# A change to a kernel

A Trainium2 kernel in Tile. Each change is traced through the code before it is run; then its result is given, and at the end why.

## The inputs

From the reference program:

~~~python
D_MODEL = 1024
BATCH = 1
SEQ = 1024
DEPTH = 1
CHUNK = 64
N_PREV_CHUNKS = 8
BAND_CHUNKS = N_PREV_CHUNKS + 1
N_HEADS = 16
HEAD_DIM = 64
D_ATTN = N_HEADS * HEAD_DIM
D_CONV = D_MODEL
CONV_WIDTH = 3
MAX_REL = 256
D_FF = 4 * D_MODEL
N_BRANCHES = 2
EPS = 1e-6
NEG_INF = -1e30
kernel_name = "chunk_causal_hybrid_attn_shortconv_block"
_drawn_inputs = setup_inputs
def setup_inputs(seed: int = 0) -> dict:
    key = jax.random.key(seed)
    ks = jax.random.split(key, 20)
    f32 = jnp.float32
    d_in = 3 * D_ATTN + 3 * D_CONV
    return {
        "x": jax.random.normal(ks[0], (BATCH, SEQ, D_MODEL), f32),
        "norm1_g": 1.0 + 0.05 * jax.random.normal(ks[1], (D_MODEL,), f32),
        "w_in": jax.random.normal(ks[2], (D_MODEL, d_in), f32) * D_MODEL ** -0.5,
        "q_norm_g": 1.0 + 0.05 * jax.random.normal(ks[3], (HEAD_DIM,), f32),
        "k_norm_g": 1.0 + 0.05 * jax.random.normal(ks[4], (HEAD_DIM,), f32),
        "rel_bias": 0.5 * jax.random.normal(ks[5], (N_HEADS, 2 * MAX_REL + 1), f32),
        "conv_w": jax.random.normal(ks[6], (CONV_WIDTH, D_CONV), f32) * CONV_WIDTH ** -0.5,
        "conv_b": 0.02 * jax.random.normal(ks[7], (D_CONV,), f32),
        "w_attn_proj": jax.random.normal(ks[8], (D_ATTN, D_MODEL), f32) * D_ATTN ** -0.5,
        "w_conv_proj": jax.random.normal(ks[9], (D_CONV, D_MODEL), f32) * D_CONV ** -0.5,
        "w_gate": jax.random.normal(ks[10], (D_MODEL, N_BRANCHES * D_MODEL), f32) * D_MODEL ** -0.5,
        "b_gate": 0.02 * jax.random.normal(ks[11], (N_BRANCHES * D_MODEL,), f32),
        "w_out": jax.random.normal(ks[12], (D_MODEL, D_MODEL), f32) * D_MODEL ** -0.5,
        "norm2_g": 1.0 + 0.05 * jax.random.normal(ks[13], (D_MODEL,), f32),
        "w_up": jax.random.normal(ks[14], (D_MODEL, D_FF), f32) * D_MODEL ** -0.5,
        "w_down": jax.random.normal(ks[15], (D_FF, D_MODEL), f32) * D_FF ** -0.5,
    }
def setup_inputs(seed=0):
    import zlib
    import numpy as np
    out = dict(_drawn_inputs(seed))
    spreads = {}
    factors = {'q_norm_g': 8.0, 'k_norm_g': 8.0, 'conv_b': 5.523, 'b_gate': 8.0}
    for name, (base, spread) in spreads.items():
        noise = np.random.default_rng([zlib.crc32(name.encode()), seed]).standard_normal(out[name].shape)
        drawn = base * np.exp(spread * noise) if base else spread * noise
        out[name] = __import__('jax').numpy.asarray(drawn.astype(out[name].dtype))
    for name, factor in factors.items():
        out[name] = (out[name] * factor).astype(out[name].dtype)
    return out
~~~

## The kernel

This version passes the check below.

~~~python
from contextlib import ExitStack
import concourse.bass as bass
import concourse.tile as tile
from concourse import mybir
from concourse._compat import with_exitstack
from concourse.masks import make_identity
F32 = mybir.dt.float32
F32R = mybir.dt.float32r
AF = mybir.ActivationFunctionType
ALU = mybir.AluOpType
AX = mybir.AxisListType
PSUM = bass.MemoryType.PSUM
DRAM = bass.MemoryType.DRAM
P = 128
S = 1024
D = 1024
NH = 16
DH = 64
FF = 4096
NT = S // P
ND = D // P
HC = 512
EPS = 1e-6
NEG = -1e30
C_BG = 0
C_CW = 16
C_CB = 40
C_GQ = 48
C_GK = 49
C_G1 = 50
C_G2 = 58
NSV = 66
@with_exitstack
def block_kernel(ctx, tc, x, xt, wqkv, wcnv, wgate, wcp, wap, wout, wup, wdown,
                 biasw, svec, out):
    nc = tc.nc
    const = ctx.enter_context(tc.tile_pool(name="const", bufs=1))
    dram = ctx.enter_context(tc.tile_pool(name="dram", bufs=1, space=DRAM))
    sv = const.tile([P, NSV], F32, name="sv")
    nc.scalar.dma_start(sv[:], svec)
    ident = const.tile([P, P], F32, name="ident")
    make_identity(nc, ident)
    ones = const.tile([P, P], F32, name="ones")
    nc.gpsimd.memset(ones[:], 1.0)
    nhalf = const.tile([P, 8], F32, name="nhalf")
    nc.gpsimd.memset(nhalf[:], -0.5)
    gq8 = const.tile([P, 1], F32, name="gq8")
    nc.vector.tensor_scalar(gq8[:], sv[:, C_GQ:C_GQ + 1], DH ** -0.5, None, op0=ALU.mult)
    last = [None]
    def pin(ins):
        if last[0] is not None:
            tc.add_manual_dep(ins.ins, last[0].ins.name, mybir.DependencyInfo(
                mybir.DependencyClass.NoSync, mybir.DependencyReason.DATA), reason="order")
        last[0] = ins
    def matmul(ps, lhsT, rhs, start, stop, chain=False):
        pin(nc.tensor.matmul(ps, lhsT, rhs, start=start, stop=stop, skip_group_check=chain))
    def transpose(o, i):
        pin(nc.tensor.transpose(o, i, ident[:]))
    def split(hi, lo, src):
        return (nc.scalar.copy(hi, src),
                nc.vector.tensor_tensor(lo, src, hi.bitcast(F32), op=ALU.subtract))
    def gate(ins):
        tc.add_manual_dep(ins.ins, last[0].ins.name, mybir.DependencyInfo(
            mybir.DependencyClass.NoSync, mybir.DependencyReason.DATA), reason="order")
        return ins
    def fetch_w(src, shape, name, pool=None):
        raw = (pool or wp[0]).tile([P] + shape, F32, name=f"r_{name}",
                                   tag="xn" if pool else "raw", bufs=2 if pool else wp[2])
        nc.sync.dma_start(raw[:], src)
        return raw
    def split_w(raw, name, gated=False):
        w = wp[0].tile([P, 2] + list(raw.shape[1:]), F32R, name=f"w_{name}", tag="w", bufs=wp[1])
        ins = split(w[:, 0], w[:, 1], raw[:])
        if gated:
            for i in ins:
                gate(i)
        return w
    def load_w(src, shape, name):
        return split_w(fetch_w(src, shape, name), name)
    def load_t(src, name):
        return [load_w(src[u], [4, P], f"{name}_{u}") for u in range(2)]
    def rstd(y, t, v):
        nc.gpsimd.tensor_tensor(y, v, nhalf[:, :v.shape[1]], op=ALU.pow)
        nc.gpsimd.tensor_tensor(t, y, y, op=ALU.mult)
        nc.gpsimd.tensor_tensor(t, t, v, op=ALU.mult)
    turn = [0]
    def bank(name):
        pool, tag = banks[turn[0] % len(banks)]
        turn[0] += 1
        return pool.tile([P, HC], F32, name=name, tag=tag)
    def t_stages(src, mov, evac, name, order=None):
        st = {}
        def load():
            st["w"] = load_t(src, name)
        def mm(c, kt):
            def go():
                if kt == 0:
                    st[c] = bank(f"ps_{name}_{c}")
                w = st["w"][kt % 2]
                for n, (i, j) in enumerate(((0, 0), (1, 0), (0, 1))):
                    matmul(st[c][:], w[:, i, kt // 2, :], mov[c][:, j, kt, :],
                           kt == 0 and n == 0, kt == ND - 1 and n == 2)
                if kt == ND - 1:
                    evac(c, st[c])
            return go
        return load, [[mm(c, kt) for kt in range(ND)] for c in range(2)]
    hpool = ExitStack()
    apool = hpool.enter_context(tc.tile_pool(name="apool", bufs=2))
    hT = [apool.tile([P, 2, ND, HC], F32R, name=f"hT{c}", tag="act") for c in range(2)]
    rr = const.tile([P, 2, NT], F32, name="rr")
    rb = const.tile([P, S], F32, name="rb")
    const.tile([P, 368], F32, name="pad")
    psm = ExitStack()
    psmm = psm.enter_context(tc.tile_pool(name="psmm", bufs=2, space=PSUM))
    banks = [(psmm, "mm")] * 2
    att = ExitStack()
    aws = ExitStack()
    aw = aws.enter_context(tc.tile_pool(name="aw", bufs=2))
    a1 = att.enter_context(tc.tile_pool(name="a1", bufs=2))
    wp = (aw, 6, 2)
    attp = ExitStack()
    pst = attp.enter_context(tc.tile_pool(name="pst", bufs=3, space=PSUM))
    pss = attp.enter_context(tc.tile_pool(name="pss", bufs=1, space=PSUM))
    psv = attp.enter_context(tc.tile_pool(name="psv", bufs=1, space=PSUM))
    aoD = [dram.tile([P, S], F32, name=f"aoD{p}") for p in range(NH // 2)]
    gD = [dram.tile([P, S], F32, name=f"gD{t}") for t in range(16)]
    mcD = [dram.tile([P, S], F32, name=f"mcD{t}") for t in range(ND)]
    yD = [dram.tile([P, S], F32, name=f"yD{t}") for t in range(ND)]
    mD = [dram.tile([P, S], F32, name=f"mD{t}") for t in range(ND)]
    x2D = [dram.tile([P, S], F32, name=f"x2D{t}") for t in range(ND)]
    h2D = [dram.tile([P, S], F32, name=f"h2D{t}") for t in range(ND)]
    uD = [dram.tile([P, S], F32, name=f"uD{t}") for t in range(FF // P)]
    def row_load(pool, st, parts=1, then=None):
        xg = pool.tile([P, ND, P], F32, name=f"xt{st}", tag="xt", bufs=4)
        n = ND // parts
        for i in range(parts):
            nc.sync.dma_start(xg[:, i * n:(i + 1) * n], xt[st, :, i * n:(i + 1) * n])
            if then:
                then(i)
        return xg
    def row_cut(xg, st, parts=1, gated=False, then=None):
        so = (st % 4) * P
        h = hT[st // 4]
        n = ND // parts
        for i in range(parts):
            k = slice(i * n, (i + 1) * n)
            g = sv[:, C_G1 + i * n:C_G1 + (i + 1) * n].unsqueeze(2).to_broadcast([P, n, P])
            ins = (nc.vector.tensor_tensor(xg[:, k], xg[:, k], g, op=ALU.mult),)
            ins += split(h[:, 0, k, so:so + P], h[:, 1, k, so:so + P], xg[:, k])
            if gated:
                for j in ins:
                    gate(j)
            if then:
                then(i)
    def row_scale(pool, sts):
        n, a = len(sts), sts[0]
        w = pool.tile([P, 4, 4], F32, name=f"rw{a}", tag="rw")
        ss, v, y, t = (w[:, i, :n] for i in range(4))
        for st in sts:
            xn = pool.tile([P, D], F32, name=f"xn{st}", tag="xn")
            nc.sync.dma_start(xn[:], x[st * P:(st + 1) * P, :])
            nc.scalar.activation(xn[:], xn[:], AF.Square, accum_out=w[:, 0, st - a:st - a + 1])
        nc.gpsimd.tensor_scalar(v, ss, 1.0 / D, EPS, op0=ALU.mult, op1=ALU.add)
        nc.gpsimd.tensor_scalar(rr[:, 1, a:a + n], v, EPS, None, op0=ALU.mult)
        rstd(y, t, v)
        nc.gpsimd.tensor_scalar(t, t, -0.5, 1.5, op0=ALU.mult, op1=ALU.add)
        nc.gpsimd.tensor_tensor(rr[:, 0, a:a + n], y, t, op=ALU.mult)
    biast = {}
    def load_bias(p, h):
        if p >= NH // 2:
            return
        bt = biast[p, h] = a1.tile([P, 5 * P], F32, name=f"b{p}_{h}", tag="bias")
        nc.sync.dma_start(bt[:], biasw[2 * p + h])
        nc.gpsimd.memset(bt[0:64, 576:640], NEG)
        nc.gpsimd.memset(bt[64:128, 0:64], NEG)
    PA = [slice(0, DH), slice(DH, P)]
    class Pair:
        pass
    def qkv_stages(p):
        c = Pair()
        c.qq, c.k2, c.qn = [None] * 2, [None] * 2, [None] * 2
        c.raw, c.ws = [None] * 4, [None] * 4
        def fetch(u, pool=None):
            c.raw[u] = fetch_w(wqkv[p, u], [2, 384], f"q{p}_{u}", pool)
        def cut(u, gated=True):
            c.ws[u] = split_w(c.raw[u], f"q{p}_{u}", gated)
        def mm(st, dt):
            hf, s4 = st // 4, st % 4
            def go():
                if st == 0 and dt == 0:
                    c.vt = a1.tile([P, NT, 2, 2, DH], F32R, name=f"vt{p}", tag="vt")
                if s4 == 0 and dt == 0:
                    c.qn[hf] = a1.tile([P, 4, 2, P], F32, name=f"qn{p}_{hf}", tag="qn")
                if dt == 0:
                    c.ps = bank(f"psq{p}_{st}")
                def mms(kt, ps, first, end):
                    for i, j in ps:
                        matmul(c.ps[:, :384], hT[hf][:, i, kt, s4 * P:(s4 + 1) * P],
                               c.ws[kt // 2][:, j, kt % 2, :], first and (i, j) == (0, 0),
                               end and (i, j) == (1, 0))
                if p == 0 and st == 0:
                    mms(dt, ((0, 0), (0, 1)), dt == 0, False)
                    if dt == ND - 1:
                        for kt in range(ND):
                            mms(kt, ((1, 0),), False, kt == ND - 1)
                else:
                    mms(dt, ((0, 0), (0, 1), (1, 0)), dt == 0, dt == ND - 1)
                if dt == ND - 1:
                    evac(st, c.ps)
            return go
        def evac(st, ps):
            hf, s4 = st // 4, st % 4
            qk = ps[:, 0:256].rearrange("p (a b) -> p a b", a=4)
            sq = aw.tile([P, 4, DH], F32, name=f"sq{p}_{st}", tag="sq")
            n = 2 if p == 0 else 1
            b, m = st % n, st - st % n
            if b == 0:
                c.qw = a1.tile([P, 3, 4 * n], F32, name=f"qw{p}_{st}", tag=f"qw{n}")
            w = c.qw
            ss, v, y = (w[:, i, 4 * b:4 * b + 4] for i in range(3))
            nc.scalar.square(sq[:], qk)
            nc.vector.tensor_reduce(ss, sq[:], axis=AX.X, op=ALU.add)
            nc.gpsimd.tensor_scalar(v, ss, 1.0 / DH, rr[:, 1, st:st + 1], op0=ALU.mult, op1=ALU.add)
            if b == n - 1:
                va, ya, ta = (w[:, i, :] for i in (1, 2, 0))
                rstd(ya, ta, va)
                nc.gpsimd.tensor_scalar(ta, ta, -0.5, 1.5, op0=ALU.mult, op1=ALU.add)
                nc.gpsimd.tensor_tensor(ya, ya, ta, op=ALU.mult)
            pv = ps[:, 256:384].rearrange("p (h d) -> p h d", h=2)
            vh, vl = c.vt[:, st, :, 0, :], c.vt[:, st, :, 1, :]
            r = rr[:, 0, st:st + 1]
            def values():
                gate(nc.scalar.activation(vh, pv, AF.Copy, scale=r))
                gate(nc.vector.scalar_tensor_tensor(vl, pv, r, vh.bitcast(F32),
                                                    op0=ALU.mult, op1=ALU.subtract))
            def normed():
                gate(nc.vector.tensor_tensor(
                    c.qn[hf][:, s4].rearrange("p a (h d) -> p (a h) d", h=2),
                    qk, y.unsqueeze(2).to_broadcast([P, 4, DH]), op=ALU.mult))
            later(VN[0], values)
            later(QN[0] + 8 * (n - 1 - b), normed)
        def tr_q(hf):
            def go():
                tq = pst.tile([P, HC], F32, name=f"tq{p}_{hf}", tag="tp")
                for s4 in range(4):
                    transpose(tq[:, s4 * P:(s4 + 1) * P], c.qn[hf][:, s4, 0, :])
                hl = a1.tile([P, 2, HC], F32R, name=f"qh{p}_{hf}", tag="qh", bufs=1)
                nc.scalar.activation(hl[:, 0], tq[:], AF.Copy, scale=gq8[:])
                nc.vector.scalar_tensor_tensor(hl[:, 1], tq[:], gq8[:], hl[:, 0].bitcast(F32),
                                               op0=ALU.mult, op1=ALU.subtract)
                c.qq[hf] = [a1.tile([P, 2, HC], F32R, name=f"q{t}{p}_{hf}", tag=f"q{t}")
                            for t in range(2)]
                for t in range(2):
                    for h in range(2):
                        for o in range(2):
                            nc.sync.dma_start(c.qq[hf][t][PA[o], h, :].bitcast(F32),
                                              hl[PA[h], t].bitcast(F32))
            return go
        def tr_k(hf):
            def go():
                tk = pst.tile([P, HC], F32, name=f"tk{p}_{hf}", tag="tp")
                for s4 in range(4):
                    transpose(tk[:, s4 * P:(s4 + 1) * P], c.qn[hf][:, s4, 1, :])
                kh = a1.tile([P, 2, HC], F32R, name=f"kh{p}_{hf}", tag="kh", bufs=1)
                gk = sv[:, C_GK:C_GK + 1]
                nc.scalar.activation(kh[:, 0], tk[:], AF.Copy, scale=gk)
                nc.vector.scalar_tensor_tensor(kh[:, 1], tk[:], gk, kh[:, 0].bitcast(F32),
                                               op0=ALU.mult, op1=ALU.subtract)
                k2 = c.k2[hf] = a1.tile([P, 2, HC], F32R, name=f"k2{p}_{hf}", tag="k2", bufs=3)
                for h in range(2):
                    for t in range(2):
                        nc.sync.dma_start(k2[PA[t], h, :].bitcast(F32), kh[PA[h], t].bitcast(F32))
            return go
        tiles = [[mm(st, dt) for dt in range(ND)] for st in range(NT)]
        return c, fetch, cut, tiles, [[tr_q(hf), tr_k(hf)] for hf in range(2)]
    def skip():
        pass
    def unit_stages(p, c, m, h):
        lo = slice(h * DH, h * DH + DH)
        pr = {}
        def scores(b):
            i = 2 * m + b
            k0, k1 = P * max(0, i - 4), P * (i + 1)
            w = k1 - k0
            qo = (i % 4) * P
            def go():
                sc = pss.tile([P, 2 * HC], F32, name=f"s{p}_{h}_{i}", tag="s")
                for f in range(2):
                    a, e = max(k0, f * HC), min(k1, (f + 1) * HC)
                    if a < e:
                        o = f * HC
                        for t in range(2):
                            matmul(sc[:, a:e], c.qq[i // 4][t][:, h, qo:qo + P],
                                   c.k2[f][:, h, a - o:e - o], t == 0, t == 1)
                pt = a2.tile([P, 5 * P], F32, name=f"p{p}_{h}_{i}", tag="pr", bufs=4)
                sm = a2.tile([P, 3], F32, name=f"sm{p}_{h}_{i}", tag="sm", bufs=4)
                pw = pt[:, :w]
                nc.vector.tensor_tensor_reduce(pw, sc[:, k0:k1], biast[p, h][:, 5 * P - w:], -1.0,
                                               3e38, ALU.add, ALU.min, sm[:, 0:1])
                nc.scalar.activation(pw, pw, AF.Exp, bias=sm[:, 0:1], scale=-1.0,
                                     accum_out=sm[:, 1:2])
                nc.vector.reciprocal(sm[:, 2:3], sm[:, 1:2])
                nc.vector.tensor_scalar(pw, pw, sm[:, 2:3], None, op0=ALU.mult)
                pr[b] = (pt, k0)
                if i == NT - 1:
                    load_bias(p + 1, h)
            return go
        j0 = max(0, 2 * m - 4)
        items = [(j, (0, 1)) for j in range(max(0, 2 * m - 3), 2 * m + 1)]
        if 2 * m - 4 >= 0:
            items.append((2 * m - 4, (0,)))
        items.append((2 * m + 1, (1,)))
        groups, n = [[]], 0
        for it in items:
            if n + len(it[1]) > 4:
                groups.append([])
                n = 0
            groups[-1].append(it)
            n += len(it[1])
        st = {"n": 0}
        def tr(g):
            def go():
                tp = pst.tile([P, HC], F32, name=f"tp{p}_{h}_{m}_{g}", tag="tp")
                n = 0
                for j, bs in groups[g]:
                    for b in bs:
                        src, k0 = pr[b]
                        transpose(tp[:, n * P:(n + 1) * P], src[:, j * P - k0:(j + 1) * P - k0])
                        n += 1
                pt = st[g] = a2.tile([P, 2, HC], F32R, name=f"pt{p}_{h}_{m}_{g}", tag="pt", bufs=3)
                split(pt[:, 0, :n * P], pt[:, 1, :n * P], tp[:, :n * P])
            return go
        def pv(g):
            def go():
                if g == 0:
                    st["av"] = psv.tile([P, 2 * P], F32, name=f"av{p}_{h}_{m}", tag="av")
                av, n = st["av"], 0
                for j, bs in groups[g]:
                    for t in range(2):
                        matmul(av[:, bs[0] * P:(bs[-1] + 1) * P],
                               c.vt[:, j, h].rearrange("p t d -> p (t d)"),
                               st[g][:, t, n * P:(n + len(bs)) * P],
                               st["n"] == 0, st["n"] == 2 * len(items) - 1)
                        st["n"] += 1
                    n += len(bs)
                if g == len(groups) - 1:
                    if m % 2 == 0 and h == 0:
                        c.ao = a2.tile([P, 4 * P], F32, name=f"ao{p}_{m}", tag="ao")
                    tm = a2.tile([DH, 2 * P], F32, name=f"tm{p}_{h}_{m}", tag="tm", bufs=1)
                    nc.scalar.copy(tm[:], av[DH:P, :])
                    nc.vector.tensor_tensor(c.ao[lo, (m % 2) * 2 * P:(m % 2 + 1) * 2 * P],
                                            av[0:DH, :], tm[:], op=ALU.add)
                    if m % 2 and h:
                        nc.sync.dma_start(aoD[p][:, (m // 2) * HC:(m // 2 + 1) * HC], c.ao[:])
            return go
        k = len(groups)
        ts = [tr(g) for g in range(k)] + [skip] * (3 - k)
        vs = [pv(g) for g in range(k)] + [skip] * (3 - k)
        return [scores(0), scores(1)], ts, vs
    now = [0]
    due = {}
    def later(n, f):
        due.setdefault(now[0] + n, []).append(f)
    def step():
        now[0] += 1
        for f in due.pop(now[0], []):
            f()
    def weave(main, fill):
        done = 0
        for n, f in enumerate(main):
            f()
            upto = len(fill) * (n + 1) // len(main)
            for g in fill[done:upto]:
                g()
            done = upto
            step()
    def plan_weights(fetch, cut):
        for n, u, f in ((18, 0, fetch), (18, 1, fetch), (24, 0, cut), (32, 1, cut),
                        (38, 2, fetch), (38, 3, fetch), (60, 2, cut), (62, 3, cut)):
            later(n, lambda f=f, u=u: f(u))
    QN, VN = [7], [9]
    pairs = [qkv_stages(p) for p in range(NH // 2)]
    cur, fetch, cut, tiles, trs = pairs[0]
    with tc.tile_pool(name="ln1", bufs=2) as ln1:
        xs = {0: row_load(ln1, 0, 2, lambda i: [fetch(u, None if i else ln1)
                                                for u in (2 * i, 2 * i + 1)])}
        xs[1] = row_load(ln1, 1)
        row_cut(xs[0], 0, 2, False, lambda i: [cut(u, False) for u in (2 * i, 2 * i + 1)])
        row_scale(ln1, [0])
        row_cut(xs[1], 1)
        xs[2] = row_load(ln1, 2)
        row_scale(ln1, [1, 2])
        xs[3] = row_load(ln1, 3)
        plan_weights(*pairs[1][1:3])
        banks = [(psmm, "mm")] * 2 + [(pst, "tp")] * 3 + [(psmm, "mm")] * 2 + [(psv, "av")]
        for st in range(NT):
            for n, f in enumerate(tiles[st]):
                f()
                if n == 0:
                    if st + 4 < NT:
                        xs[st + 4] = row_load(ln1, st + 4)
                    if st in (1, 3, 5):
                        row_scale(ln1, list(range(st + 2, min(st + 4, NT))))
                if n == 1 and st + 2 < NT:
                    row_cut(xs[st + 2], st + 2, 1, True)
                step()
            if st == 2:
                for h in range(2):
                    load_bias(0, h)
            if st == 5:
                for f in trs[0]:
                    f()
        QN[0], VN[0] = 5, 1
        turn[0] = 0
        banks = [(psmm, "mm")] * 2
    dg = [None]
    def diag(st):
        def go():
            if st == 0:
                dg[0] = a1.tile([P, NT, P], F32, name="dg", tag="qh", bufs=1)
            gate(nc.vector.tensor_scalar(dg[0][:, st, :], ident[:], rr[:, 0, st:st + 1], None,
                                         op0=ALU.mult))
        return go
    def spread_rows(c):
        def go():
            ps = pst.tile([P, HC], F32, name=f"rb{c}", tag="tp")
            for s4 in range(4):
                matmul(ps[:, s4 * P:(s4 + 1) * P], ones[:], dg[0][:, 4 * c + s4, :], True, True)
            nc.scalar.copy(rb[:, c * HC:(c + 1) * HC], ps[:])
        return go
    att2 = ExitStack()
    a2 = att2.enter_context(tc.tile_pool(name="a2", bufs=2, side="right"))
    def gate_parts(t):
        def ev(c, ps):
            g = aw.tile([P, HC], F32, name=f"gp{t}_{c}", tag="sq", bufs=2)
            nc.vector.tensor_tensor(g[:], ps[:], rb[:, c * HC:(c + 1) * HC], op=ALU.mult)
            nc.sync.dma_start(gD[t][:, c * HC:(c + 1) * HC], g[:])
        return t_stages(wgate[t // 2, 2 * (t % 2):2 * (t % 2) + 2], hT, ev, f"g{t}")
    def gate_stages(t):
        load, halves = gate_parts(t)
        halves[0][0] = (lambda f: lambda: (load(), f()))(halves[0][0])
        return halves[0] + halves[1]
    prev = None
    NG = 5
    for p in range(NH // 2):
        nxt = None
        if p + 1 < NH // 2:
            nxt, fetch, cut, tiles, ntrs = pairs[p + 1]
            if p + 2 < NH // 2:
                plan_weights(*pairs[p + 2][1:3])
            fl = sum(tiles, [])
            fill = (fl[:10] + trs[1][:1] + fl[10:14] + trs[1][1:] + fl[14:42] + ntrs[0][:1]
                    + fl[42:46] + ntrs[0][1:] + fl[46:])
            if p == 0:
                for st in range(NT):
                    fill.insert(fill.index(fl[20 + st]), diag(st))
                for c in range(2):
                    fill.insert(fill.index(fl[31 + 3 * c]), spread_rows(c))
        else:
            gs = sum([gate_stages(t) for t in range(NG)], [])
            fill = gs[:10] + trs[1][:1] + gs[10:14] + trs[1][1:] + gs[14:]
            ntrs = None
        main = []
        for m in range(4):
            for h in range(2):
                u = unit_stages(p, cur, m, h)
                if prev is not None:
                    t, v = prev[1], prev[2]
                    main += [u[0][0], t[0], t[1], u[0][1], t[2], v[0], v[1], v[2]]
                else:
                    main += [u[0][0], skip, skip, u[0][1]] + [skip] * 4
                prev = u
        if nxt is None:
            t, v = prev[1], prev[2]
            main += [t[0], t[1], v[0], t[2], v[1], v[2]]
        weave(main, fill)
        cur, trs = nxt, ntrs
    att2.close()
    attp.close()
    att.close()
    psm.close()
    ps8 = ctx.enter_context(tc.tile_pool(name="ps8", bufs=8, space=PSUM))
    banks = [(ps8, "x")]
    class Work:
        def __init__(self, name, e, stg, tt, side="right"):
            self.n = (e, stg, tt)
            self.pool = ctx.enter_context(tc.tile_pool(name=name, bufs=1, side=side))
        def e(self, name):
            return self.pool.tile([P, HC], F32, name=name, tag="e", bufs=self.n[0])
        def stg(self, name):
            return self.pool.tile([P, S], F32, name=name, tag="stg", bufs=self.n[1])
        def tt(self, name):
            return self.pool.tile([P, HC], F32, name=name, tag="tt", bufs=self.n[2])
    bw = Work("bw", 4, 2, 3)
    wk = ctx.enter_context(tc.tile_pool(name="wk", bufs=1, side="right"))
    jss = ExitStack()
    jsr = jss.enter_context(tc.tile_pool(name="jsr", bufs=1, side="right"))
    PROD = {1: ("a11", 0), 2: ("a12", 1), 3: ("s4", 2), 4: ("a22", 6), 5: ("s1", 3),
            6: ("s2", 4), 7: ("s3", 5)}
    ORDER = (1, 2, 6, 7, 5, 4, 3)
    def etile(name):
        return bw.e(name)
    def slot(pool, j, name, fetch):
        b = []
        for r in range(2):
            src = bw.stg(f"b{name}{j}_{r}")
            fetch(src[:], 2 * j + r)
            b.append([src[:, cols(c)] for c in range(2)])
        o = pool[0].tile([P, 7, 2, HC], F32R, name=f"o{name}{j}", tag=pool[1])
        def put(i, x):
            split(o[:, i, 0, :], o[:, i, 1, :], x)
        def minus(i, x, y):
            t = bw.tt(f"t{name}{j}_{i}")
            nc.vector.tensor_tensor(t[:], x, y, op=ALU.subtract)
            put(i, t[:])
            return t[:]
        put(0, b[0][0])
        t1 = minus(3, b[0][1], b[0][0])
        put(1, b[1][0])
        t2 = minus(4, b[1][1], t1)
        put(2, b[1][1])
        minus(5, b[1][1], b[0][1])
        minus(6, b[1][0], t2)
        return o
    def from_dram(tiles, first=0):
        return lambda dst, kt: nc.sync.dma_start(dst, tiles[first + kt][:])
    def cols(c):
        return slice(c * HC, (c + 1) * HC)
    def weights(src, name):
        a = {}
        for n, k in enumerate(("a11", "a12", "a21", "a22")):
            a[k] = fetch_w(src[n], [4, P], f"{name}_{k}")
        w = {i: split_w(a[PROD[i][0]], f"{name}_{i}") for i in (1, 2)}
        for k, x, y, op in (("s1", "a21", "a22", ALU.add), ("s2", "s1", "a11", ALU.subtract),
                            ("s3", "a11", "a21", ALU.subtract), ("s4", "a12", "s2", ALU.subtract)):
            if k in ("s1", "s2"):
                a[k] = wk.tile([P, 4, P], F32, name=f"{name}_{k}", tag="ss", bufs=2)
            else:
                a[k] = a[{"s3": "a21", "s4": "a12"}[k]]
            nc.vector.tensor_tensor(a[k][:], a[x][:], a[y][:], op=op)
        for i in ORDER[2:]:
            w[i] = split_w(a[PROD[i][0]], f"{name}_{i}")
        return w
    def mms(ps, w, o, i, j, start, stop, chain):
        x = o[j]
        for n, (u, v) in enumerate(((0, 0), (1, 0), (0, 1))):
            matmul(ps[:], w[i][:, u, j, :], x[:, PROD[i][1], v, :], start and n == 0,
                   stop and n == 2, chain)
    def snap(ps, name):
        e = etile(name)
        nc.scalar.copy(e[:], ps[:])
        return e
    def product(src, o, name, ev, wide=None, w=None):
        w = w or weights(src, name)
        if not wide:
            a = bank(f"pa_{name}")
            def whole(ps, i, start, stop):
                for j in range(4):
                    mms(ps, w, o, i, j, start and j == 0, stop and j == 3, True)
            whole(a, 1, True, True)
            if ev.sums:
                ev.add(0, 0, a, True, False)
            else:
                s1 = snap(a, f"s1_{name}")
            c = bank(f"pc_{name}")
            whole(c, 2, True, True)
            if ev.sums:
                ev.add(0, 0, c, False, True)
            else:
                ev.put(0, 0, c, s1)
            whole(a, 6, False, True)
            if ev.sums:
                ev.add(1, 0, a, True, False)
            else:
                u2 = snap(a, f"u2_{name}")
            b = bank(f"pb_{name}")
            whole(b, 7, True, True)
            if ev.sums:
                ev.add(1, 1, b, True, False)
            else:
                s7 = snap(b, f"s7_{name}")
            whole(a, 5, False, True)
            if ev.sums:
                ev.add(1, 1, a, False, True)
            else:
                ev.put(1, 1, a, s7)
            whole(b, 4, False, True)
            if ev.sums:
                ev.add(1, 0, b, False, True)
            else:
                ev.put(1, 0, b, u2)
            whole(a, 3, False, True)
            if ev.sums:
                ev.add(0, 1, a, True, True)
            else:
                ev.put(0, 1, a, None)
            return
        ps = {}
        for n, j in enumerate(wide):
            for i in ORDER:
                if n == 0:
                    ps[i] = bank(f"p{i}_{name}")
                mms(ps[i], w, o, i, j, n == 0, n == 3, False)
        s1 = snap(ps[1], f"s1_{name}")
        u2, u4 = etile(f"u2_{name}"), etile(f"u4_{name}")
        nc.vector.tensor_tensor(u2[:], ps[6][:], s1[:], op=ALU.add)
        if ev.sums:
            ev.add(0, 0, ps[2], True, False)
            ev.add(0, 0, s1, False, True)
        else:
            ev.put(0, 0, ps[2], s1)
        nc.vector.tensor_tensor(u4[:], ps[5][:], u2[:], op=ALU.add)
        nc.vector.tensor_tensor(u2[:], ps[7][:], u2[:], op=ALU.add)
        if not ev.sums:
            v = etile(f"u5_{name}")
            nc.vector.tensor_tensor(v[:], ps[7][:], u4[:], op=ALU.add)
        for (r, cc), p, e in (((0, 1), 3, u4), ((1, 0), 4, u2)):
            if ev.sums:
                ev.add(r, cc, ps[p], True, False)
                ev.add(r, cc, e, False, True)
            else:
                ev.put(r, cc, ps[p], e)
        if ev.sums:
            ev.add(1, 1, ps[7], True, False)
            ev.add(1, 1, u4, False, True)
        else:
            ev.put(1, 1, None, v)
    class Put:
        sums = False
        def __init__(self, put):
            self.put = put
    class Add:
        sums = True
        def __init__(self, add):
            self.add = add
    def total(ps, e):
        if ps is None or e is None:
            return ps or e
        nc.vector.tensor_tensor(e[:], ps[:], e[:], op=ALU.add)
        return e
    def times(out, ps, e, x):
        v = total(ps, e)
        nc.vector.tensor_tensor(out, v[:], x, op=ALU.mult)
    def value(out, ps, e):
        if ps is None or e is None:
            nc.scalar.copy(out, (ps or e)[:])
        else:
            nc.vector.tensor_tensor(out, ps[:], e[:], op=ALU.add)
    def phase(jobs, o, leave, first, half=None, then=None):
        for n, (src, name, ev) in enumerate(jobs):
            product(src, o, name, ev, (0, 1, 2, 3) if n == 0 else
                    leave if n == len(jobs) - 1 else None, None if n else first)
            if n == half:
                then()
    def fetch_h(d, kt):
        nc.sync.dma_start(d.rearrange("p (s q) -> p s q", s=NT),
                          xt[:, :, kt, :].rearrange("s p q -> p s q"))
        nc.vector.scalar_tensor_tensor(d, d, sv[:, C_G1 + kt:C_G1 + kt + 1], rb[:],
                                       op0=ALU.mult, op1=ALU.mult)
    ho = [None] * 4
    ho[0] = slot((jsr, "js"), 0, "h", fetch_h)
    gst = {t: gate_parts(t) for t in range(NG, 8)}
    for t in range(NG, 8):
        gst[t][0]()
    wp = (wk, 7, 5)
    first = weights(wgate[4], "g4")
    for c in range(2):
        for t in range(NG, 8):
            for f in gst[t][1][c]:
                f()
        ho[c + 1] = slot((apool, "act"), c + 1, "h", fetch_h)
    aws.close()
    jls = ExitStack()
    jsl = jls.enter_context(tc.tile_pool(name="jsl", bufs=1))
    ho[3] = slot((jsl, "js"), 3, "h", fetch_h)
    def gate_job(i):
        def put(r, c, ps, e):
            g = total(ps, e)
            if g is ps:
                g = snap(ps, f"gp{i}_{r}{c}")
            nc.sync.dma_start(gD[2 * i + r][:, cols(c)], g[:])
        return wgate[i], f"g{i}", Put(put)
    cvs = ExitStack()
    cv = cvs.enter_context(tc.tile_pool(name="cv", bufs=1))
    def conv_jobs(i):
        st = {}
        def put_c(r, c, ps, e):
            if "u" not in st:
                st["u"] = cv.tile([P, 2, S + 2], F32, name=f"u{i}", tag="u")
                nc.gpsimd.memset(st["u"][:, :, 0:2], 0.0)
            value(st["u"][:, r, 2 + c * HC:2 + (c + 1) * HC], ps, e)
        def put_x(r, c, ps, e):
            u = st["u"][:, r, 2 + c * HC:2 + (c + 1) * HC]
            times(u, ps, e, u)
            st["n"] = st.get("n", 0) + 1
            if st["n"] == 4:
                y = st["y"] = cv.tile([P, 2, S], F32, name=f"y{i}", tag="y")
                for q in range(2):
                    t = 2 * i + q
                    cw = [sv[:, C_CW + 8 * n + t:C_CW + 8 * n + t + 1] for n in range(3)]
                    nc.scalar.activation(y[:, q], st["u"][:, q, 2:], AF.Identity, scale=cw[2],
                                         bias=sv[:, C_CB + t:C_CB + t + 1])
                    for n in (1, 0):
                        nc.vector.scalar_tensor_tensor(y[:, q], st["u"][:, q, n:n + S], cw[n],
                                                       y[:, q], op0=ALU.mult, op1=ALU.add)
        def put_b(r, c, ps, e):
            y = st["y"][:, r, cols(c)]
            times(y, ps, e, y)
            nc.sync.dma_start(yD[2 * i + r][:, cols(c)], y)
        return [(wcnv[k, i], f"{n}{i}", Put(f))
                for k, n, f in ((1, "c", put_c), (2, "x", put_x), (0, "b", put_b))]
    jobs = [gate_job(4)] + sum([conv_jobs(i) for i in range(4)], [])
    jobs += [gate_job(i) for i in range(5, 8)]
    phase(jobs, ho, (0, 3, 1, 2), first)
    cvs.close()
    jls.close()
    hpool.close()
    jss.close()
    nw = ctx.enter_context(tc.tile_pool(name="nw", bufs=1))
    ssq = nw.tile([P, S], F32, name="ssq")
    sp = nw.tile([P, S], F32, name="sp")
    def ktile(pool, name):
        return pool.tile([P, 2, S], F32R, name=name, tag="kt", bufs=8)
    def ktiles(pool, name, tiles, first=0):
        out = []
        for k in range(ND):
            src = bw.stg(f"b{name}{k}")
            nc.sync.dma_start(src[:], tiles[first + k][:])
            o = ktile(pool, f"{name}{k}")
            split(o[:, 0, :], o[:, 1, :], src[:])
            out.append(o)
        return out
    def plain(src, o, name, ev, lead=3, then=None):
        def group(ts, outer):
            w = {t: [load_w(src[t // 2, 2 * (t % 2) + u], [4, P], f"{name}{t}_{u}")
                     for u in range(2)] for t in ts}
            ps = {}
            if callable(ops[0]):
                ops[0] = ops[0]()
            o = ops[0]
            def mm(t, c, kt):
                if kt == 0:
                    ps[t, c] = bank(f"ps_{name}{t}_{c}")
                for n, (i, v) in enumerate(((0, 0), (1, 0), (0, 1))):
                    matmul(ps[t, c][:], w[t][kt % 2][:, i, kt // 2, :], o[kt][:, v, cols(c)],
                           kt == 0 and n == 0, kt == ND - 1 and n == 2)
                if kt == ND - 1:
                    ev(t, c, ps[t, c])
            if outer:
                for kt in range(ND):
                    for t in ts:
                        for c in range(2):
                            mm(t, c, kt)
            else:
                for t in ts:
                    for c in range(2):
                        for kt in range(ND):
                            mm(t, c, kt)
        ops = [o]
        group(list(range(lead)), True)
        if then:
            then()
        for t in range(lead, ND):
            group([t], t == ND - 1)
    kas, kbs = ExitStack(), ExitStack()
    kta = kas.enter_context(tc.tile_pool(name="kta", bufs=1, side="right"))
    ktb = kbs.enter_context(tc.tile_pool(name="ktb", bufs=1))
    def gate_of(t, c):
        g = bw.e(f"gl{t}_{c}")
        nc.sync.dma_start(g[:], gD[t][:, cols(c)])
        nc.scalar.activation(g[:], g[:], AF.Sigmoid, bias=sv[:, C_BG + t:C_BG + t + 1])
        return g
    ak = []
    def ev_cp(t, c, ps):
        g = gate_of(ND + t, c)
        nc.vector.tensor_tensor(g[:], ps[:], g[:], op=ALU.mult)
        nc.sync.dma_start(mcD[t][:, cols(c)], g[:])
    plain(wcp, lambda: ktiles(kta, "yk", yD), "cp", ev_cp, 2,
          lambda: ak.extend(ktiles(ktb, "ak", aoD)))
    mk = [None] * ND
    def ev_ap(t, c, ps):
        if c == 0:
            mk[t] = ktile(kta, f"mk{t}")
        g = gate_of(t, c)
        mc = bw.stg(f"mc{t}_{c}")[:, :HC]
        nc.sync.dma_start(mc, mcD[t][:, cols(c)])
        nc.vector.tensor_tensor(g[:], ps[:], g[:], op=ALU.mult)
        nc.vector.tensor_tensor(g[:], g[:], mc, op=ALU.add)
        split(mk[t][:, 0, cols(c)], mk[t][:, 1, cols(c)], g[:])
    plain(wap, ak, "ap", ev_ap)
    nc.vector.tensor_scalar(sp[:], rb[:], 1.0, None, op0=ALU.add)
    nc.vector.reciprocal(sp[:], sp[:])
    nc.vector.tensor_tensor(sp[:], sp[:], rb[:], op=ALU.mult)
    kbs.close()
    jls = ExitStack()
    jul = jls.enter_context(tc.tile_pool(name="jul", bufs=2))
    xos = ExitStack()
    xo = xos.enter_context(tc.tile_pool(name="xo", bufs=4))
    h2o = [None] * 4
    def ev_out(t, c, ps):
        a = xo.tile([P, HC], F32, name=f"x{t}_{c}", tag="x")
        nc.sync.dma_start(a.rearrange("p (s q) -> p s q", s=4),
                          xt[4 * c:4 * c + 4, :, t, :].rearrange("s p q -> p s q"))
        nc.vector.tensor_tensor(a[:], ps[:], a[:], op=ALU.add)
        nc.sync.dma_start(x2D[t][:, cols(c)], a[:])
        h = bw.e(f"h{t}_{c}")
        nc.vector.scalar_tensor_tensor(h[:], a[:], sv[:, C_G2 + t:C_G2 + t + 1],
                                       sp[:, cols(c)], op0=ALU.mult, op1=ALU.mult)
        nc.sync.dma_start(h2D[t][:, cols(c)], h[:])
        if t == 0:
            nc.scalar.square(ssq[:, cols(c)], a[:])
        else:
            nc.scalar.square(a[:], a[:])
            nc.vector.tensor_tensor(ssq[:, cols(c)], ssq[:, cols(c)], a[:], op=ALU.add)
        if c == 1 and t in (1, 3):
            h2o[t // 2] = slot((jul, "js"), t // 2, "n", from_dram(h2D))
    plain(wout, mk, "o", ev_out)
    first = weights(wup[0], "u0")
    xos.close()
    kas.close()
    jrs = ExitStack()
    jur = jrs.enter_context(tc.tile_pool(name="jur", bufs=2, side="right"))
    for j in range(2, 4):
        h2o[j] = slot((jur, "js"), j, "n", from_dram(h2D))
    def up_job(i):
        def put(r, c, ps, e):
            t = 2 * i + r
            e = total(ps, e)
            if e is ps:
                e = snap(ps, f"ur{t}_{c}")
            nc.vector.scalar_tensor_tensor(e[:], e[:], 0.0, e[:], op0=ALU.max, op1=ALU.mult)
            nc.sync.dma_start(uD[t][:, cols(c)], e[:])
        return wup[i], f"u{i}", Put(put)
    ms = rb
    def mean_square():
        for c in range(2):
            ps = bank(f"ss2_{c}")
            matmul(ps[:], ones[:], ssq[:, cols(c)], True, True)
            m = ms[:, cols(c)]
            nc.vector.tensor_scalar(m, ps[:], 1.0 / D, EPS, op0=ALU.mult, op1=ALU.add)
            for _ in range(2):
                nc.vector.tensor_tensor(m, m, sp[:, cols(c)], op=ALU.mult)
            nc.vector.reciprocal(m, m)
    phase([up_job(i) for i in range(16)], h2o, (2, 3, 0, 1), first, 7, mean_square)
    jls.close()
    jrs.close()
    ktd = ctx.enter_context(tc.tile_pool(name="ktd", bufs=1, side="right"))
    acc = [[None] * 2 for _ in range(ND)]
    def ktile(pool, name):
        return pool.tile([P, 2, S], F32R, name=name, tag="kt", bufs=NKD)
    NKD = 12
    accp = ctx.enter_context(tc.tile_pool(name="accp", bufs=1))
    acc = [accp.tile([P, S], F32, name=f"acc{t}") for t in range(ND)]
    for k in range(4):
        def uk(k=k):
            return ktiles(ktd, f"uk{k}_", uD, 8 * k)
        def ev_d(t, c, ps):
            a = acc[t][:, cols(c)]
            if k == 0:
                nc.scalar.copy(a, ps[:])
            else:
                nc.vector.tensor_tensor(a, ps[:], a, op=ALU.add)
            if k == 3:
                x2 = bw.e(f"xr{t}_{c}")
                nc.sync.dma_start(x2[:], x2D[t][:, cols(c)])
                nc.vector.tensor_tensor(a, a, ms[:, cols(c)], op=ALU.mult)
                nc.vector.tensor_tensor(a, a, x2[:], op=ALU.add)
                nc.sync.dma_start(out[t * P:(t + 1) * P, cols(c)], a)
        plain(wdown[k], uk if k == 0 else uk(), f"d{k}_", ev_d, 3 if k else 2)
def _layout(inputs):
    import numpy as np
    g = {k: np.asarray(v) for k, v in inputs.items()}
    c = np.ascontiguousarray
    w_in = g["w_in"]
    w = w_in[:, :3072].reshape(4, 2, P, 3, 8, P).transpose(4, 0, 2, 1, 3, 5)
    wqkv = c(w).reshape(8, 4, P, 2, 384)
    def pairs(a):
        n = a.shape[1] // 256
        return c(a.reshape(4, 2, P, n, 2, P).transpose(3, 4, 1, 2, 0, 5)).reshape(n, 4, P, 4, P)
    wcnv = np.stack([pairs(w_in[:, 3072 + 1024 * i:4096 + 1024 * i]) for i in range(3)])
    wdown = np.stack([pairs(g["w_down"][1024 * i:1024 * i + 1024]) for i in range(4)])
    xt = c(g["x"][0].reshape(8, P, 8, P).transpose(0, 3, 2, 1))
    idx = np.clip(np.arange(P)[:, None] - np.arange(5 * P)[None, :] + 512, -256, 256) + 256
    biasw = c(g["rel_bias"][:, idx])
    sv = np.concatenate([
        g["b_gate"].reshape(16, P).T,
        g["conv_w"].reshape(24, P).T,
        g["conv_b"].reshape(8, P).T,
        np.tile(g["q_norm_g"], 2)[:, None],
        np.tile(g["k_norm_g"], 2)[:, None],
        g["norm1_g"].reshape(8, P).T,
        g["norm2_g"].reshape(8, P).T], axis=1)
    return {
        "x": c(g["x"][0]), "xt": xt, "wqkv": wqkv, "wcnv": c(wcnv), "wgate": pairs(g["w_gate"]),
        "wcp": pairs(g["w_conv_proj"]), "wap": pairs(g["w_attn_proj"]),
        "wout": pairs(g["w_out"]), "wup": pairs(g["w_up"]), "wdown": c(wdown),
        "biasw": biasw, "svec": c(sv),
    }
def kernel(**inputs):
    import concourse.bacc as _bacc
    from concourse.bass_utils import run_bass_kernel_spmd as _run
    nc = _bacc.Bacc("TRN2", target_bir_lowering=False, num_devices=1,
                     dynamic_dma_scratch_size=1024)
    arrays, args = {}, []
    for name, a in _layout(inputs).items():
        arrays[f"in_{name}_dram"] = a
        args.append(nc.dram_tensor(f"in_{name}_dram", a.shape, mybir.dt.from_np(a.dtype),
                                   kind="ExternalInput").ap())
    args.append(nc.dram_tensor("out_0_dram", (D, S), F32, kind="ExternalOutput").ap())
    with tile.TileContext(nc) as tc:
        block_kernel(tc, *args)
    r = _run(nc, [arrays], core_ids=[0])
    import numpy as np
    return np.ascontiguousarray(r.results[0]["out_0_dram"].T)[None]
~~~

## The check

Each version is built for the chip and then run in the instruction-level simulator with its race detector on. The run must end, and the outputs must be finite and agree with the reference within bounds. A version can fail by a data race, a semaphore race, a deadlock, NaN or inf, wrong values, a read of memory that it has not written, or a refusal by the build. The simulator fills memory that was never written with NaN and refuses most reads of bytes that still belong to an earlier tile. Tile gives a tile its slot at its first write; tiles of one tag take their slots in the order in which the code first writes them, while other ready work may be reordered; a deadlock over slots is found when the kernel is built. The race detector takes semaphore waits and drains, with what follows from them, as order. Queue order serves between TensorE's matmuls and transposes, except in the row-tile case below; on another engine it does not order a compute instruction's write after an earlier compute instruction's read, whatever the distance. It also counts as data races, when nothing orders them, two engines on one PSUM bank and 32-partition quadrant, reads included; two matmuls from different row tiles of one tiling mode into one bank and quadrant; and two Pool instructions in which different Q7 cores both read or both write the same 16 partitions, the cores being counted from each operand's start partition. A wait on an engine's compute instruction covers its earlier compute instructions. Most reads of SBUF or PSUM bytes last written under another tensor's name are refused, padding included.

## Change 1, to the kernel above

~~~diff
--- before.py
+++ after.py
@@ -441,7 +441,7 @@
         halves[0][0] = (lambda f: lambda: (load(), f()))(halves[0][0])
         return halves[0] + halves[1]
     prev = None
-    NG = 5
+    NG = 4
     for p in range(NH // 2):
         nxt = None
         if p + 1 < NH // 2:
@@ -491,7 +491,7 @@
             return self.pool.tile([P, S], F32, name=name, tag="stg", bufs=self.n[1])
         def tt(self, name):
             return self.pool.tile([P, HC], F32, name=name, tag="tt", bufs=self.n[2])
-    bw = Work("bw", 4, 2, 3)
+    bw = Work("bw", 4, 3, 3)
     wk = ctx.enter_context(tc.tile_pool(name="wk", bufs=1, side="right"))
     jss = ExitStack()
     jsr = jss.enter_context(tc.tile_pool(name="jsr", bufs=1, side="right"))
@@ -662,7 +662,7 @@
     gst = {t: gate_parts(t) for t in range(NG, 8)}
     for t in range(NG, 8):
         gst[t][0]()
-    wp = (wk, 7, 5)
+    wp = (wk, 9, 5)
     first = weights(wgate[4], "g4")
     for c in range(2):
         for t in range(NG, 8):
@@ -732,11 +732,13 @@
         return out
     def plain(src, o, name, ev, lead=3, then=None):
         def group(ts, outer):
-            w = {t: [load_w(src[t // 2, 2 * (t % 2) + u], [4, P], f"{name}{t}_{u}")
-                     for u in range(2)] for t in ts}
+            w = {}
+            for t in ts:
+                w[t] = [load_w(src[t // 2, 2 * (t % 2) + u], [4, P], f"{name}{t}_{u}")
+                        for u in range(2)]
+                if callable(ops[0]):
+                    ops[0] = ops[0]()
             ps = {}
-            if callable(ops[0]):
-                ops[0] = ops[0]()
             o = ops[0]
             def mm(t, c, kt):
                 if kt == 0:
@@ -771,11 +773,17 @@
         nc.scalar.activation(g[:], g[:], AF.Sigmoid, bias=sv[:, C_BG + t:C_BG + t + 1])
         return g
     ak = []
+    def row_factor():
+        gate(nc.vector.tensor_scalar(sp[:], rb[:], 1.0, None, op0=ALU.add))
+        gate(nc.vector.reciprocal(sp[:], sp[:]))
+        gate(nc.vector.tensor_tensor(sp[:], sp[:], rb[:], op=ALU.mult))
     def ev_cp(t, c, ps):
+        if t == 5 and c:
+            row_factor()
         g = gate_of(ND + t, c)
         nc.vector.tensor_tensor(g[:], ps[:], g[:], op=ALU.mult)
         nc.sync.dma_start(mcD[t][:, cols(c)], g[:])
-    plain(wcp, lambda: ktiles(kta, "yk", yD), "cp", ev_cp, 2,
+    plain(wcp, lambda: ktiles(kta, "yk", yD), "cp", ev_cp, 1,
           lambda: ak.extend(ktiles(ktb, "ak", aoD)))
     mk = [None] * ND
     def ev_ap(t, c, ps):
@@ -788,9 +796,6 @@
         nc.vector.tensor_tensor(g[:], g[:], mc, op=ALU.add)
         split(mk[t][:, 0, cols(c)], mk[t][:, 1, cols(c)], g[:])
     plain(wap, ak, "ap", ev_ap)
-    nc.vector.tensor_scalar(sp[:], rb[:], 1.0, None, op0=ALU.add)
-    nc.vector.reciprocal(sp[:], sp[:])
-    nc.vector.tensor_tensor(sp[:], sp[:], rb[:], op=ALU.mult)
     kbs.close()
     jls = ExitStack()
     jul = jls.enter_context(tc.tile_pool(name="jul", bufs=2))
@@ -841,7 +846,7 @@
             for _ in range(2):
                 nc.vector.tensor_tensor(m, m, sp[:, cols(c)], op=ALU.mult)
             nc.vector.reciprocal(m, m)
-    phase([up_job(i) for i in range(16)], h2o, (2, 3, 0, 1), first, 7, mean_square)
+    phase([up_job(i) for i in range(16)], h2o, (1, 2, 3, 0), first, 7, mean_square)
     jls.close()
     jrs.close()
     ktd = ctx.enter_context(tc.tile_pool(name="ktd", bufs=1, side="right"))
@@ -866,7 +871,7 @@
                 nc.vector.tensor_tensor(a, a, ms[:, cols(c)], op=ALU.mult)
                 nc.vector.tensor_tensor(a, a, x2[:], op=ALU.add)
                 nc.sync.dma_start(out[t * P:(t + 1) * P, cols(c)], a)
-        plain(wdown[k], uk if k == 0 else uk(), f"d{k}_", ev_d, 3 if k else 2)
+        plain(wdown[k], uk if k == 0 else uk(), f"d{k}_", ev_d, 3 if k else 1)
 def _layout(inputs):
     import numpy as np
     g = {k: np.asarray(v) for k, v in inputs.items()}
~~~

### Trace

1. The diff, hunk by hunk.
 - `NG = 5` to `4`: the last pair's fill computes gate tiles 0..3, and `gst` now covers t = 4..7. It touches tag "w" of `aw` and the banks of `ps8`.
 - `Work("bw", 4, 3, 3)`: tag "stg" goes from 2 to 3 slots of 4096 bytes.
 - `wp = (wk, 9, 5)`: tag "w" of `wk` goes from 7 to 9 slots of 4096 bytes.
 - `group` in `plain`: `ops[0]()` now runs after the first tile's weight loads rather than after all of them.
 - `row_factor`: the three `sp` instructions move into `ev_cp` at t = 5, c = 1, each with `gate`.
 - `plain(wcp, ...)`: lead 2 to 1.
 - Up phase: leave order (2, 3, 0, 1) to (1, 2, 3, 0).
 - `plain(wdown[k], ...)`: lead 2 to 1 for k > 0.

2. NG in the last pair. `gs` is now 4 x 16 = 64 entries in place of 80. The slices `gs[:10]`, `gs[10:14]` and `gs[14:]` stay in range, and both entries of `trs[1]` are still inserted. Each gate tile's load runs in its first entry, and its two halves follow before the next tile, so at most a few "w" slots are needed at once. This part closes.

3. NG after attention. The lines are `gst = {t: gate_parts(t) for t in range(NG, 8)}`, then `for t in range(NG, 8): gst[t][0]()`. Each `gst[t][0]` is `load`, which sets `st["w"] = load_t(src, name)`, and `load_t` makes two tiles through `load_w`. `split_w` takes them from `wp[0]` with `tag="w", bufs=wp[1]`. At this moment `wp` is still `(aw, 6, 2)`, because `wp = (wk, 9, 5)` stands after the load loop. The trips are:
 - t = 4: w tiles 1 and 2.
 - t = 5: w tiles 3 and 4.
 - t = 6: w tiles 5 and 6, so the six slots are full.
 - t = 7: w tiles 7 and 8, which need the slots of tiles 1 and 2.
 With NG = 5 there were three tiles and exactly six w tiles.

4. Question: can w tiles 1 and 2 be released before t = 7 needs its weights? Their readers are the matmuls of g4 for both halves, since `mm(c, kt)` reads `st["w"][kt % 2]` for c = 0 and c = 1. The consuming loop is `for c in range(2): for t in range(NG, 8): for f in gst[t][1][c]: f()`. The TensorE order as written is g4 c0, g5 c0, g6 c0, g7 c0, then g4 c1, g5 c1, g6 c1, g7 c1. The last read of g4's first w tile is kt = 6 of c = 1, and of its second kt = 7 of c = 1. Both lie after the whole of g7 c0.

5. Could the scheduler move g4 c1 ahead of g7 c0? Every matmul goes through `pin`, which adds a manual dependency on `last[0]`, the matmul or transpose before it. The chain is therefore fixed: g4 c1 follows g7 c0. g7 c0 at kt = 0 reads w tile 7. Tile 7 has its first write in `split` (`nc.scalar.copy(hi, src)`), which needs a slot of tag "w" in `aw`. Slots come free only when one of tiles 1..6 has had its last read; each of those belongs to g4, g5 or g6 and has its last read in c = 1. The cycle is: write of tile 7 waits for the release of a w tile, that release waits for a c = 1 matmul, that matmul waits for g7 c0, and g7 c0 waits for the write of tile 7. No schedule breaks it.

6. Question: could a seventh slot exist by another route? The tag's count is `wp[1]` = 6 in `aw`, and the nine slots of the new `wp` belong to pool `wk`. `aws.close()` comes after the loop. The `ho[c + 1]` slots in between use `apool`, not "w". Nothing supplies another slot, so the wait stands.

7. Space, since the build could refuse first. In bytes at the load of `gst`:
 - const: 288 + 512 + 512 + 32 + 32 + 64 + 4096 + 1472 = 7008, small tiles rounded to 32.
 - `apool`: 2 x 32768 = 65536.
 - `aw`: raw 2 x 3072, w 6 x 6144, sq 2 x 2048 = 47104.
 - `bw`: 8192 + 12288 + 6144 = 26624.
 - `wk`: w 36864, raw 10240, ss 4096 = 51200.
 - `jsr`: 7 x 2 x 512 x 4 = 28672.
 The sum is 226144. The Trainium skill's SBUF page gives 224 KiB active per partition, 229376 bytes; with the scratch set to 1024 that leaves 228352 if nothing else is reserved. It fits by 2208 bytes. The conv phase, with `jsl` 28672 and `cv` about 16416 in place of `aw`, comes to 224128. The cp phase is 7008 + 8192 + 65536 + 65536 + 51200 + 26624 = 224096, and the down phase, with `accp` 32768 and `ktd` 98304, is the same. All are below, on the assumption about the reserve.

8. `group`: `callable(ops[0])` is false after the first call, so the tiles are made once, and `o = ops[0]` follows. With lead 1, `group([0], True)` uses two banks, and the later groups one tile each; two w tiles per group fit in nine slots.

9. `row_factor`: it writes `sp` from `rb`. `rb` was filled by `spread_rows` and is rewritten as `ms` only in `mean_square`, later. `sp` is first read in `ev_out`, after the whole cp pass. `gate` adds only NoSync edges on earlier matmuls; Tile still tracks the data dependencies. This closes.

10. Leave order (1, 2, 3, 0): `mms` gets start at n = 0 and stop at n = 3 for any permutation of the four j, so each product still sums all four. This closes too.

11. Weighing. The slot cycle of steps 3 to 5 is certain on every schedule and would be found when the kernel is built. The space sums are tight but fit on the printed figures, and the remaining hunks close. The forecast is a deadlock over the "w" slots of `aw`, with the t = 7 gate weights unable to get a slot.

Verdict before the run: it deadlocks (chance of passing: 3 in 100).

### Result

The version deadlocked.

~~~text
DeadlockException: Deadlock detected!
Tile w_g7_0_7026 (needed by I-7027, InstTensorCopy from kernel.py::60) is waiting for a slot of tag 'w' of pool 'aw' (bufs=6); all of that tag's slots are held by w_g4_0_6996, w_g4_1_7001, w_g5_0_7006, w_g5_1_7011, w_g6_0_7016, w_g6_1_7021.
Tile bh2_1_7325 (needed by I-7326, InstDMACopy from kernel.py::656) is waiting for a slot of tag 'stg' of pool 'bw' (bufs=3); all of that tag's slots are held by bh1_0_7181, bh1_1_7184, bh2_0_7322.
Tile oh1_7187 (needed by I-7188, InstTensorCopy from kernel.py::60) is waiting for a slot of tag 'act' of pool 'apool' (bufs=2); all of that tag's slots are held by hT0_76, hT1_77.
Tile th1_6_7206 (needed by I-7207, InstTensorTensor from kernel.py::514) is waiting for a slot of tag 'tt' of pool 'bw' (bufs=3); all of that tag's slots are held by th1_3_7190, th1_4_7196, th1_5_7202.
Tile w_c0_6_7514 (needed by I-7515, InstTensorCopy from kernel.py::60) is waiting for a slot of tag 'w' of pool 'wk' (bufs=9); all of that tag's slots are held by w_c0_1_7502, w_c0_2_7505, w_g4_1_7042, w_g4_2_7045, w_g4_3_7066, w_g4_4_7063, w_g4_5_7060, w_g4_6_7054, w_g4_7_7057.
Tile r_x0_a21_7632 (needed by I-7633, InstDMACopy from kernel.py::69) is waiting for a slot of tag 'raw' of pool 'wk' (bufs=5); all of that tag's slots are held by r_c0_a12_7496, r_c0_a21_7498, r_c0_a22_7500, r_x0_a11_7628, r_x0_a12_7630.
If the tiles on a line above must be live at the same time, raise bufs= for their tag or give some of them another tag.
  line 915, in kernel: with tile.TileContext(nc) as tc:
~~~

## Trying a fix

Steps 3 to 5 found it: `w_g7_0_7026` needs a seventh slot of tag 'w' in 'aw' (bufs=6), while both weight tiles of g4, g5 and g6 stay live until their second halves. The repair takes g7's two from 'wk'.

~~~diff
--- before.py
+++ after.py
@@ -662,6 +662,7 @@
     gst = {t: gate_parts(t) for t in range(NG, 8)}
     for t in range(NG, 8):
+        if t == 7:
+            wp = (wk, 9, 5)
         gst[t][0]()
-    wp = (wk, 9, 5)
     first = weights(wgate[4], "g4")
     for c in range(2):
~~~

Tiles g4 to g6 fill the six slots of `aw`; g7's two and the seven of `weights(wgate[4], "g4")` fill the nine of `wk`. The five raw slots turn over, since each split or sum releases one without waiting for g7's matmuls. No byte is added, so the peak stays 226144. The main risk is a refusal over space or a later fault that the deadlock hid; both look less likely than a pass. Chance of passing: 85 in 100.

The patched version passed the check.

The run shows that no cycle over slots is left once g7's two tiles take slots of `wk`; the patched version was not run on a chip. One sentence of the try is too broad: not each split or sum releases a raw slot. The raw tile of `a11`, for one, is read by its split and by `s2`, and is free only after `s3`. The slots still turn over, since every reader of a raw tile is a split or a sum, and none of those for g7 or for `weights(wgate[4], "g4")` waits for g7's matmuls. The patch cures the fault and keeps every setting of the change; only the line `wp = (wk, 9, 5)` moves. It gives up the two `wk` slots that could take the first conv weights ahead: those now wait for g7's last reads. Raising `aw` to eight slots would need 12288 bytes, against step 7's spare 2208.

## Why change 1 failed

The rule comes from the code: `wp` is read when `load_t` runs, and a slot comes free only after its tile's last read. Weights loaded ahead of a pinned chain that reads every earlier tile again after it first needs the newest must therefore all have slots at once. Before the change, `NG = 5` left three gate tiles, which needed exactly the six slots of `aw`.

On a chip. The build stops while the instructions are being ordered, so no program exists and nothing reaches a chip.

The trace in hindsight. Steps 3 to 5 decided the case, and they hold.

Step 1 is false about `plain(wdown[k], ...)`: `3 if k else 2` became `3 if k else 1`, so the lead goes from 2 to 1 for k = 0 and stays 3 for k > 0. The forecast does not rest on it.

Step 9 is false in one place: "`sp` is first read in `ev_out`"; `row_factor` itself reads it earlier, in `nc.vector.reciprocal(sp[:], sp[:])` and the multiply. The order is still kept, as Tile tracks those dependencies.

Step 7's sums recount to 226144, 224128 and 224096 bytes; the reserve was an assumption. The patched version keeps the same pools and passes, so the doubt about space is settled for this check, and the lead, leave-order and `row_factor` changes pass together with it. The deadlock hid no second fault that this check finds.

To carry over. When a loop bound that sets how many weight tiles are loaded ahead is changed, count the tiles live at once against the `bufs` of tag 'w' in the pool that `wp` names at that point. The newest tile counts, and so does each earlier tile that the pinned matmul order still reads after it first needs the newest.
